# A change to a kernel

A Trainium2 kernel in raw Bass. Each change is traced through the code before it is run; then its result is given, and at the end why.

## The inputs

From the reference program:

~~~python
D_MODEL = 1024
BATCH = 1
SEQ = 512
DEPTH = 2
DEC_BATCH = 8
DEC_SEQ = 1
PAST_LEN = 1024
PAGE_SIZE = 128
N_HEADS = 16
HEAD_DIM = 64
KV_HEADS_A = 4
KV_HEADS_B = 2
G_A = N_HEADS // KV_HEADS_A
G_B = N_HEADS // KV_HEADS_B
IDX_HEADS = 8
IDX_DIM = 64
TOPK_MAX = 256
WINDOW = 128
Q_BLOCK = 128
N_BUCKETS = 32
MAX_DISTANCE = 128
D_FF = 4 * D_MODEL
ALPHA = (2 * DEPTH) ** 0.25
BETA = (8 * DEPTH) ** -0.25
N_A_LAYERS = (DEPTH + 1) // 2
N_B_LAYERS = DEPTH // 2
LN_EPS = 1e-5
NEG = -1e30
ATTN_SCALE = HEAD_DIM ** -0.5
IDX_SCALE = IDX_HEADS ** -0.5 * IDX_DIM ** -0.5
A_SIZES = [N_HEADS * HEAD_DIM, KV_HEADS_A * HEAD_DIM, KV_HEADS_A * HEAD_DIM, IDX_HEADS * IDX_DIM, IDX_DIM, IDX_HEADS]
A_IN = sum(A_SIZES)
A_SPLIT_POINTS = [int(c) for c in np.cumsum(A_SIZES)[:-1]]
B_SIZES = [N_HEADS * HEAD_DIM, KV_HEADS_B * HEAD_DIM, KV_HEADS_B * HEAD_DIM]
B_IN = sum(B_SIZES)
B_SPLIT_POINTS = [int(c) for c in np.cumsum(B_SIZES)[:-1]]
~~~

The reference program's inputs, by name, type and shape:

~~~text
x_prompt: float32 [1, 512, 1024]
x_sample: float32 [8, 1, 1024]
cache_k: float32 [1, 80, 128, 4, 64]
cache_v: float32 [1, 80, 128, 4, 64]
cache_idx_k: float32 [1, 80, 128, 64]
state_win_k: float32 [1, 8, 128, 2, 64]
state_win_v: float32 [1, 8, 128, 2, 64]
page_table: int32 [8, 8]
rel_bias_table: float32 [32, 16]
a_w_in: float32 [1, 1024, 2120]
a_w_out: float32 [1, 1024, 1024]
a_idx_ln_g: float32 [1, 64]
a_idx_ln_b: float32 [1, 64]
b_w_in: float32 [1, 1024, 1280]
b_w_out: float32 [1, 1024, 1024]
b_sink: float32 [1, 16]
ln1_g: float32 [2, 1024]
ln1_b: float32 [2, 1024]
ln2_g: float32 [2, 1024]
ln2_b: float32 [2, 1024]
mlp_w1: float32 [2, 1024, 4096]
mlp_w2: float32 [2, 4096, 1024]
~~~

## The kernel

This version passes the check below. Parts that the changes do not touch are left out, as marked.

~~~python
from contextlib import ExitStack
import math
import numpy as np
import concourse.bass as bass
from concourse import mybir
F32 = mybir.dt.float32
F32R = mybir.dt.float32r
I32 = mybir.dt.int32
BF16 = mybir.dt.bfloat16
ALU = mybir.AluOpType
ACT = mybir.ActivationFunctionType
AXX = mybir.AxisListType.X
P = 128
D = 1024
KT = D // P
SEQ, DB = 512, 8
TOK = SEQ + DB
TG = TOK // 2
NH, HD = 16, 64
PAST, PAGE = 1024, 128
NPG = PAST // PAGE
POOL_PAGES = 80
IDXH = 8
TOPK_P, TOPK_S = 128, 256
NB_, MAXD = 32, 128
ALPHA = (2 * 2) ** 0.25
NEG = -1e30
TAKEN = -3.0e38
EPS = 1e-5
QSCALE = HD ** -0.5
ISCALE = IDXH ** -0.5 * HD ** -0.5
QT = SEQ // P
NATW = HD + IDXH + 256
# ... lines 34 to 37 left out
POOL_LO = (8, 16)
# ... lines 39 to 114 left out
def bucket(dist):
    n = np.maximum(np.asarray(dist), 0)
    exact = NB_ // 2
    nf = np.maximum(n, exact).astype(np.float32)
    large = exact + (np.log(nf / np.float32(exact)) / np.float32(math.log(MAXD / exact))
                     * np.float32(NB_ - exact)).astype(np.int32)
# ... lines 121 to 127 stand in the diff
    i, j = np.arange(P)[:, None], np.arange(P)[None, :]
    c[:, C_ID:C_ID + P] = np.eye(P)
    c[:, C_ONE:C_ONE + P] = 1.0 / D
    c[:, C_CAUS:C_CAUS + P] = np.where(j <= i, 0.0, NEG)
# ... lines 132 to 138 stand in the diff
                        one_hot(P - 1 - np.arange(P))], axis=1)
    return c, np.ascontiguousarray(h)
def digit_steps():
    h = np.tile(np.arange(NH, dtype=np.uint64), DB)
# ... lines 143 to 152 left out
def program(nc, io):
    with ExitStack() as ctx:
# ... lines 155 to 157 left out
        def place(name, shape, dt=F32, at=None):
            n = int(np.prod(shape[1:]))
            if at is None:
                at = words[0]
                words[0] += (n + 7) // 8 * 8
            off = (base + 31) // 32 * 32 + 4 * at
            assert off + 4 * n <= usable, (name, off + 4 * n, usable)
            return nc.alloc_sbuf_tensor_at(name, shape, dt, offset=off)
        def sem(name):
            return ctx.enter_context(nc.semaphore(name))
        UQ = place("UQ", [P, 14, TOK])
        YA = place("YA", [P, KT, TOK], at=6 * TOK)
        SEQS = place("SEQS", [16, 640], at=12 * TOK)
        X32 = place("X32", [P, KT, TOK])
        KVX = place("KVX", [P, 2, NPG, 256], at=14 * TOK)
        xw = words[0]
        XH = place("XH", [P, KT, TOK], F32R)
        XL = place("XL", [P, KT, TOK], F32R)
        KVR = [place(f"KVR{n}", [P, NPG, 256], at=xw + n * KT // 2 * TOK) for n in range(4)]
        BT = place("BT", [P, NH, 512], at=xw + 16640)
        KVB = place("KVB", [P, 4, NPG, 256], at=xw + 16640)
        hw = words[0]
# ... lines 180 to 186 stand in the diff
        PTB = place("PTB", [P, 2, 1024], at=hw + 3072)
        OV = place("OV", [112, 2, 256], at=hw + 4104 + 1032)
        KVI = place("KVI", [P, 2, NPG, 256], at=hw)
        BT0 = place("BT0", [P, NH, P], at=0)
        MK0 = place("MK0", [P, P], BF16, at=hw + 7472)
        DG = place("DG", [P, P], at=hw + 7344)
        PD = place("PD", [P, 1025], at=hw + 4096)
        KW = BT[:, 0:DB, 0:129]
        PBB = place("PBB", [P, 2, 1024], at=0)
        words[0] = xw + 16640 + NH * 512
        KVW = place("KVW", [P, 2, NPG, 256], at=words[0])
        WHI = place("WHI", [P, 2, KT, P], F32R)
        WLO = place("WLO", [P, 2, KT, P], F32R)
# ... lines 200 to 202 left out
        PTD = place("PTD", [P, NPG, P], at=rw)
        WRAW = place("WRAW", [P, 3, KT, P], at=words[0])
        words[0] += 2 * KT * P
        NAT = place("NAT", [P, 5, NATW])
# ... lines 207 to 213 left out
        WN = place("WN", [P, KT, NATW])
        SC = place("SC", [P, 3, 512], at=ww)
        MK12 = place("MK12", [P, 640], BF16, at=ww + 1536)
        MK3 = place("MK3", [P, 512], BF16, at=hw + 7600)
        RS = place("RS", [P, 2, 512], at=ww + 1536)
        VW = place("VW", [P, DB, P], at=ww)
        QBB = place("QBB", [P, DB * 144], at=ww + 1024)
# ... lines 221 to 227 left out
        SQS = place("SQS", [P, TOK], at=ww + 1544)
        SQA = place("SQA", [P, TOK], at=ww + 2064)
# ... lines 230 to 235 stand in the diff
        HHX = place("HHX", [P, 3, 4, TG], F32R, at=0)
        HLX = place("HLX", [P, 3, 4, TG], F32R, at=14 * TOK)
# ... lines 238 to 242 left out
        CST = place("CST", [P, C_END])
# ... lines 244 to 247 left out
        TREP = place("TREP", [NB_, P])
        LNP = place("LNP", [P, 4, 2, KT])
# ... lines 250 to 261 stand in the diff
        KST = place("KST", [P, 5, 6])
        KMV = place("KMV", [P, 5, 2])
# ... lines 264 to 273 left out
        slot_hi = (WHI[:, 0], WHI[:, 1], WQ[:, 0], WK[:, 0],
                   WBT[:, 0:KT, 0:P], WBT[:, 0:KT, P:2 * P])
# ... lines 276 to 282 left out
        PS = ctx.enter_context(nc.psum_tensor("PS", [P, 8, 512], F32))
        PSF = PS[:].rearrange("p a b -> p (a b)")
# ... lines 285 to 298 left out
        toe_out, toe_skew = sem("toe_out"), sem("toe_skew")
        toe_in = [sem(f"toe_in{t}") for t in range(QT)]
# ... lines 301 to 305 left out
        ev_act, ev_dve = sem("ev_act"), sem("ev_dve")
# ... lines 307 to 309 left out
        nat_mm, nat_ev = sem("nat_mm"), sem("nat_ev")
        kstat, ksd, kid = sem("kstat"), sem("ksd"), sem("kid")
# ... lines 312 to 317 stand in the diff
        r_ind, r_dig, ord_in = sem("r_ind"), sem("r_dig"), sem("ord_in")
        wd_ready, wb_ev = sem("wd_ready"), sem("wb_ev")
# ... lines 320 to 338 left out
        z_nat, z_qb, bwin = sem("z_nat"), sem("z_qb"), sem("bwin")
# ... lines 340 to 368 left out
        def load_page(eng, n, pg):
            fetch_page(eng, n, pg, page_number(eng, n, pg))
# ... lines 371 to 406 left out
        def _(sp):
# ... lines 408 to 428 left out
            sp.dma_start(bseq, SEQS[:]).then_inc(toe_out, 16)
# ... lines 430 to 442 left out
            sp.wait_ge(toe_out, 16)
            sp.dma_start(bass.AP(tensor=bskew.tensor, offset=0,
                                 ap=[[NH * SKEW + P // QUART, QUART], [SKEW, NH], [1, 640]]),
                         bass.AP(tensor=bseq.tensor, offset=0,
                                 ap=[[0, QUART], [640, NH], [1, 640]])).then_inc(toe_skew, 16)
            early(POOL_LO[0] // 2, 1)
            sp.wait_ge(toe_skew, 16)
            sp.wait_ge(is_relu, 3 * IDXH)
            sp.wait_ge(ds_mm, 3)
# ... lines 452 to 454 left out
            for u in range(POOL_LO[0] + 2, POOL_LO[1]):
                sp.wait_ge(lo_pool, LO_PIECES * (u - 1 - POOL_LO[0]))
# ... lines 457 to 469 left out
            sp.dma_start(io["vp"], NAT[:, 0:QT, HD + IDXH:NATW]).then_inc(outs, 16)
            sp.dma_start(io["vs"], NAT[0:DB, 4, HD + IDXH:NATW]).then_inc(outs, 16)
# ... lines 472 to 484 left out
            sp.dma_start(io["wkT"], UQ[:, 4, SEQ - P:SEQ]).then_inc(outs, 16)
            sp.dma_start(io["wv"], NAT[:, QT - 1, 0:P]).then_inc(outs, 16)
            later_units(B_IN // 2 + 4)
            for b in range(DB):
                sp.dma_start(VW[P - 1:P, b, :], NAT[b:b + 1, 4, 0:P]).then_inc(vwin_in, 16)
# ... lines 490 to 505 left out
        def _(pool):
            nc.gpsimd.memset(NAT[:, 4, :], 0.0).then_inc(z_nat, 1)
            nc.gpsimd.memset(QB[:], 0.0).then_inc(z_qb, 1)
            pool.wait_ge(pt_in, 16)
            for half in range(2):
                for c in range(4 - half * IDX_SP):
                    for pg in range(NPG):
                        load_index_page(pool, half, c, pg, idx_in)
            def low_part(u, slot):
                pool.wait_ge(hi_done, u + 1)
                for q in range(LO_PIECES):
                    k = slice(q * KT // LO_PIECES, (q + 1) * KT // LO_PIECES)
                    nc.gpsimd.tensor_tensor(WLO[:, slot, k], WRAW[:, slot, k],
                                            WHI[:, slot, k].bitcast(F32),
                                            ALU.subtract).then_inc(lo_pool, 1)
            for n in (6, 7):
# ... lines 522 to 535 stand in the diff
                low_part(u, u % 2)
            pool.wait_ge(bt_back, 16 * 4)
            for h in range(NH):
                nc.gpsimd.tensor_tensor(BT[:, h, 256:512], BT[:, h, 256:512],
                                        CST[:, C_WIN:C_WIN + 2 * P], ALU.add
                                        ).then_inc(bwin, 1)
        @block.tensor
        def _(pe):
            def unit(u, slot, hi, lo, waits=None, apart=False):
                w_hi, w_lo = (RNH, RNL) if apart else (WHI, WLO)
                for k in range(KT):
                    if waits and k in waits:
                        waits[k]()
                    for w, parts in ((w_hi, (hi, lo)), (w_lo, (hi,))):
                        tile = w[:, S1 + k // 4, k % 4, :] if apart else w[:, slot, k, :]
                        for x in parts:
                            for g in range(2):
                                mm = pe.matmul(PS[:, 2 * slot + g, 0:TG], tile,
# ... lines 554 to 556 left out
                    if u == A_OUT - 1 and k == KT // 2 - 1:
                        mm.then_inc(x_used, 1)
                mm.then_inc(unit_done, 1)
# ... lines 560 to 568 left out
            def wait_lo(u):
                if u < POOL_LO[0]:
                    pe.wait_ge(lo_dve, u + 1)
                elif u < POOL_LO[1]:
                    pe.wait_ge(lo_pool, LO_PIECES * (u + 1 - POOL_LO[0]))
                else:
                    pe.wait_ge(lo_dve, u + 1 - LO_SKIP)
            def part(bank, slot, k, g, hi, lo, done=None):
                for w, parts in ((slot_hi[slot], (hi, lo)), (slot_lo[slot], (hi,))):
                    for x in parts:
                        mm = pe.matmul(PS[:, bank, 0:TG], w[:, k, :],
# ... lines 580 to 582 left out
                if k == KT - 1 and done is not None:
                    mm.then_inc(done, 1)
            def first_mean(n, ev):
                pe.wait_ge(ev_dve, ev + 1)
                for g in range(2):
                    mm = pe.matmul(PS[:, 4 + g, 0:TG], ones, YA[:, 0, TG * g:TG * g + TG],
                                   start=True, stop=True)
                mm.then_inc(mp_mm, 1)
# ... lines 591 to 647 left out
            def mlp(n, base, ev_base):
# ... lines 649 to 669 left out
                def sevens(c):
# ... lines 671 to 705 left out
                    def product(p, block, ks):
# ... lines 707 to 711 left out
                        for k in ks:
                            hidden_block(p, block, k)
                            for w, x, first in ((RNH, hi, True), (RNH, lo, False),
                                                (RNL, hi, False)):
                                mm = pe.matmul(PS[:, bank, 0:TG], w[:, at, k, :], x[:, k, :],
                                               start=(first and k == 0), stop=(k == 3 and w is RNL))
                        if ks[-1] == 3:
                            mm.then_inc(unit_done if block in (A12, A22) else prod, 1)
# ... lines 720 to 746 left out
            def prompt_attention(tn, ktile, vtile, between=None, masked=False, ahead=None):
# ... lines 748 to 760 left out
                def logits(i):
# ... lines 762 to 774 left out
                    for e, g, at in tn.heads_at(i):
                        r = slice(HD * e, HD * e + HD)
                        at += tn.logits_at(i)
                        mm = pe.matmul(PSF[:, at:at + w],
# ... lines 779 to 781 left out
                    mm.then_inc(qk_mm, 1)
                def turn(i):
# ... lines 784 to 789 left out
                    for e, g, at in tn.heads_at(i):
                        for o in range(at, at + (hi - lo) * P, P):
                            mm = pe.transpose(PSF[:, 2048 + o:2048 + o + P],
                                              tn.pb[i % 3][:, o:o + P], ident)
                    mm.then_inc(pt_mm, 1)
                def output(i):
# ... lines 796 to 800 left out
                    for kb in range(hi - lo):
                        for e in range(2):
                            probs = tn.ptb[i % 2][:, 512 * e:512 * e + pairs * w].rearrange(
                                "p (g w) -> p g w", w=w)
                            mm = pe.matmul(PS[HD * e:HD * e + HD, 6 + i % 2, 0:pairs * P],
# ... lines 806 to 808 left out
                    mm.then_inc(o_mm, 1)
# ... lines 810 to 826 left out
            for k in range(KT):
                if k % 2 == 0:
                    pe.wait_ge(x_in[k // 2], 32)
                for t in range(5):
                    m = P if t < QT else DB
                    mm = pe.matmul(PS[0:m, t, 0:NATW], X32[:, k, t * P:t * P + m], WN[:, k, :],
                                   start=(k == 0), stop=(k == KT - 1))
                    if k == KT - 1:
                        mm.then_inc(nat_mm, 1)
# ... lines 836 to 841 left out
            items = [(t, h) for t in range(1, QT) for h in range(IDXH)]
            spans = ((0, 512), (512, 1024), (1024, 1025))
            def index_scores(n0, n1):
                for n in range(n0, n1):
                    t, h = items[n]
                    if n >= 4:
                        pe.wait_ge(is_relu, n - 3)
                    r = slice(HD * (h % 2), HD * (h % 2) + HD)
                    pe.matmul(PS[:, 4 + n % 4, 0:(t + 1) * P],
                              UQ[r, h // 2, t * P:(t + 1) * P], KIT[r, 0:(t + 1) * P],
                              start=True, stop=True).then_inc(is_mm, 1)
            def sample_scores():
                pe.wait_ge(is_relu, len(items))
                pe.wait_ge(qib_ready, 1)
# ... lines 856 to 864 stand in the diff
                    pe.wait_ge(ds_relu, n + 1)
                    mm = pe.matmul(PSF[:, 2048 + c0:2048 + c1], WB[:], SR[:, c0:c1],
                                   start=True, stop=True)
                mm.then_inc(ds_sum, 1)
            def digit(slot):
                if slot in SLOT_OF:
                    r = SLOT_OF.index(slot)
                    pe.wait_ge(r_ind, r + 1)
                    pe.matmul(PS[:, 7, r:r + 1], CST[:, C_BLK:C_BLK + P], IND[:],
                              start=True, stop=True).then_inc(r_dig, 1)
            for u in range(STATIC_UNITS):
                if u == 2:
                    pe.wait_ge(kid, 1)
                    for t in range(QT):
                        pe.transpose(PS[:, 4, t * P:(t + 1) * P],
                                     KID[:, t, :, :].rearrange("p a d -> p (a d)"), ident)
                    pe.transpose(PS[:, 5, 0:DB], KID[0:DB, 4, :, :].rearrange("p a d -> p (a d)"),
# ... lines 882 to 888 stand in the diff
                    pe.wait_ge(ev_act, 4)
                if u == 6:
                    sample_scores()
                wait_lo(u)
                if u >= 2:
# ... lines 894 to 901 stand in the diff
                    between = {0: lambda: digit(slot), 4: lambda: digit(slot + 1)}
                unit(u, u % 2, XH, XL, between)
            pe.wait_ge(ds_ev, 1)
            for c0, c1 in spans:
                pe.matmul(PSF[:, 2048 + c0:2048 + c1], TREP[:], ohd[:, c0:c1], start=True,
                          stop=False)
            pe.wait_ge(qb_ready, 1)
            for gp in range(2):
                if gp:
                    pe.wait_ge(qb_ready, 2)
                for quad in (range(0, 4), range(4, 8)):
# ... lines 913 to 915 left out
                    for c0 in (0, 512, 1024):
                        for n in quad:
# ... lines 918 to 920 left out
                            if c0 < 1024:
                                mm = pe.matmul(PSF[r, 2048 + c0:2048 + c0 + 512], q,
# ... lines 923 to 925 left out
                                if gp == 1 and c0 == 512:
                                    mm.then_inc(kv_used, 1)
                            else:
                                mm = pe.matmul(PSF[r, 3072:3073], q,
                                               UQ[:, 4 + gp, SEQ + b:SEQ + b + 1],
                                               start=False, stop=end)
            mm.then_inc(dl_mm, 1)
            def sample_out(b):
                return PS[32 * (b % 4):32 * (b % 4) + NH, 6 + b // 4, 0:256]
            def sample_values():
# ... lines 936 to 947 left out
                for quad in (range(0, 4), range(4, 8)):
                    for b in quad:
                        wait_kv(DB + b)
                    for k in range(NPG):
                        for b in quad:
                            mm = pe.matmul(sample_out(b), PTD[:, k, NH * b:NH * b + NH],
                                           kv_place(DB + b)[:, k, :], start=False,
                                           stop=(k == NPG - 1))
                            if k == NPG - 1:
                                mm.then_inc(kv_used, 1)
            pe.wait_ge(idr_ready, 1)
            def sample_a(i):
                if i == -1:
                    sample_values()
                if i == 0:
                    pe.wait_ge(ov_ev, 2)
                    for q in range(2):
                        for gp in range(2):
                            o = 256 * q + 128 * gp
                            mm = pe.transpose(PS[:, 7, o:o + 112], OV[:, q, gp * P:(gp + 1) * P],
                                              CST[0:112, 0:112])
                    mm.then_inc(do_mm, 1)
# ... lines 970 to 979 left out
            def turn_values():
                for t in range(QT):
                    pe.transpose(PS[:, 4, t * P:(t + 1) * P], UQ[:, 5, t * P:(t + 1) * P], ident)
                pe.transpose(PS[0:DB, 5, 0:P], UQ[:, 5, SEQ:TOK], ident).then_inc(vt_mm, 1)
            def input_tiles(j):
# ... lines 985 to 994 left out
                for k in range(k0, k0 + 4):
                    for w, parts in ((WHI, (XH, XL)), (WLO, (XH,))):
                        for x in parts:
                            for g in range(2):
                                mm = pe.matmul(PS[:, g, 0:TG], w[:, l % 2, k, :],
# ... lines 1000 to 1002 left out
                if k0:
                    mm.then_inc(unit_done, 1)
            def sample_b(i):
                if i == 10:
# ... lines 1007 to 1009 left out
                    for b in range(DB):
                        mm = pe.matmul(PS[:, 1, 0:P], QBB[:, b * P:(b + 1) * P],
                                       KW[:, b, 1:129], start=False, stop=(b == DB - 1))
                    mm.then_inc(dl_mm, 1)
# ... lines 1014 to 1016 left out
                if i == 13:
                    pe.wait_ge(dt_ev, 3)
                    pe.wait_ge(vwin_in, 16 * DB)
                    for b in range(DB):
                        mm = pe.matmul(PS[:, 1, P + b * NH:P + (b + 1) * NH], VW[:, b, :],
                                       PTDB[:, b * NH:(b + 1) * NH], start=True, stop=True)
                    mm.then_inc(do_mm, 1)
# ... lines 1024 to 1046 left out
        def _(act):
# ... lines 1048 to 1055 left out
            def mlp(n, base, ev_base, nxt):
# ... lines 1057 to 1060 left out
                def rectify(c, m, amid=None, after_high=None):
# ... lines 1062 to 1068 left out
                    nc.scalar.activation(RL[:].rearrange("p (g t) -> p g t", g=2),
                                         src, ACT.Relu).then_inc(relu_done, 1)
# ... lines 1071 to 1089 left out
                def start_sums(g, *ks):
# ... lines 1091 to 1093 left out
                    for k in ks:
                        nc.scalar.activation(YA[:, k:k + 2, c], X32[:, k:k + 2, c], ACT.Copy,
                                             scale=float(ALPHA)).then_inc(ya_init, 1)
# ... lines 1097 to 1127 left out
                def first_tiles():
                    pair = 4 * SEVEN * layer
                    def relu(m):
# ... lines 1131 to 1133 left out
                        nc.scalar.activation(RL[:].rearrange("p (g t) -> p g t", g=2),
                                             quad_banks(m), ACT.Relu).then_inc(relu_done, 1)
# ... lines 1136 to 1188 left out
            def last_units(n, b, ev, nxt):
# ... lines 1190 to 1217 left out
                def odd(g, q):
                    c = slice(TG * g, TG * g + TG)
                    act.wait_ge(scaled, 8 * n + 4 * g + q + 1)
                    for k in range(2 * q + even_on_dve(n, g, q), 2 * q + 2):
                        ins = nc.scalar.activation(X32[:, k, c], YA[:, k, c], ACT.Identity,
                                                   scale=LNP[:, n, 0, k:k + 1],
# ... lines 1224 to 1239 left out
                nc.scalar.activation(MP[:].rearrange("p (g t) -> p g t", g=2), PS[:, 4:6, 0:TG],
                                     ACT.Copy, scale=float(KT)).then_inc(mp_ev, 1)
# ... lines 1242 to 1366 left out
            for t in range(5):
                m = P if t < QT else DB
                act.wait_ge(nat_mm, t + 1)
                nc.scalar.activation(NAT[0:m, t, :], PS[0:m, t, 0:NATW], ACT.Copy
                                     ).then_inc(nat_ev, 1)
            act.wait_ge(seq_mm, 1)
            nc.scalar.activation(SEQS[:], PSF[0:16, 3072:3072 + 640], ACT.Copy
                                 ).then_inc(seq_ev, 1)
# ... lines 1375 to 1404 stand in the diff
                else:
                    nc.scalar.activation(UQ[:, u, :].rearrange("p (g t) -> p g t", g=2),
                                         banks(u % 2), ACT.Copy, scale=QSCALE
                                         ).then_inc(ev_act, 1)
                if u == 2:
                    act.wait_ge(kit_mm, 1)
                    nc.scalar.activation(KIT[:, 0:512], PS[:, 4, :], ACT.Copy
                                         ).then_inc(kit_ev, 1)
                    nc.scalar.activation(KIT[:, 512:520], PS[:, 5, 0:DB], ACT.Copy
# ... lines 1414 to 1421 stand in the diff
                    act.dma_start(io["kis"], KID[0:DB, 4, 0, :]).then_inc(outs, 16)
                if u == 8:
                    act.wait_ge(outs, 16 * 2)
                    act.wait_ge(ikn_ready, 1)
                    with act.Fori(0, 4) as pg:
                        load_page(act, 12, pg)
                if 6 <= u < 8:
                    with act.Fori(4 * (u % 2), 4 * (u % 2) + 4) as pg:
                        load_page(act, 2, pg)
            nc.scalar.activation(PNEW[0:1, 0:1], EPSC[0:1, :], ACT.Exp)
            load_values(act, 2, numbers)
            def load_bias(t):
                c0, c1 = 384 - P * t, 512 - P * t
# ... lines 1435 to 1474 left out
            for j in range(4):
                act.wait_ge(unit_done, B_IN + j + 1)
                nc.scalar.activation(UQ[:, 4 + j, :].rearrange("p (g t) -> p g t", g=2),
                                     quad_banks(j), ACT.Copy,
                                     scale=QSCALE if j >= 2 else 1.0).then_inc(ev_act, 1)
# ... lines 1480 to 1483 left out
            nc.scalar.activation(NAT[0:DB, 4, 0:P], PS[0:DB, 5, 0:P], ACT.Copy).then_inc(vt_ev, 1)
            def query_evict(j):
                if j % 2 and j < 12:
                    l = 4 + j // 2
                    act.wait_ge(unit_done, B_IN + l + 1)
                    nc.scalar.activation(UQ[:, 4 + l, :].rearrange("p (g t) -> p g t", g=2),
                                         banks(0), ACT.Copy, scale=QSCALE).then_inc(ev_act, 1)
# ... lines 1491 to 1514 left out
        def _(dve):
# ... lines 1516 to 1521 left out
            def low_part(u, slot):
                if isinstance(u, int):
                    dve.wait_ge(hi_done, u + 1)
                V.tensor_tensor(WLO[:, slot], WRAW[:, slot], WHI[:, slot].bitcast(F32),
                                ALU.subtract).then_inc(lo_dve, 1)
            def banks(slot):
                return PS[:, 2 * slot:2 * slot + 2, 0:TG]
            def mlp(n, base, ev_base, nxt):
# ... lines 1530 to 1617 left out
                def weight_sum(sv, p, block):
# ... lines 1619 to 1628 left out
                    elif block == S1:
                        dve.wait_ge(s_sum, 3 * q + 1)
                        V.tensor_tensor(SRAW[:].rearrange("p s k m -> p s (k m)"),
                                        WRAW[:, 1:3, 0:4].rearrange("p s k m -> p s (k m)"),
                                        a22.rearrange("p (o k) m -> p o (k m)", o=1).broadcast_to(
                                            [P, 2, 4 * P]), ALU.add).then_inc(s_sum, 1)
# ... lines 1635 to 1653 left out
                def take(sv, p, block):
# ... lines 1655 to 1658 left out
                    if block in (A12, A22):
                        to = YA[:, 2 * p + (block == A22), :].rearrange("p (g t) -> p g t", g=2)
                    else:
                        to = SUM1[:, p:p + 1, :] if block == A11 else SUM56[:, p]
# ... lines 1663 to 1729 left out
                for m in range(8):
# ... lines 1731 to 1738 left out
                    if m < len(steps):
                        if m:
                            dve.wait_ge(comb, 7 * layer + m)
                        to, more = steps[m]
                        V.tensor_tensor(to, to, more, ALU.add).then_inc(comb, 1)
# ... lines 1744 to 1746 left out
            def last_units(n, b, ev, residual, nxt):
# ... lines 1748 to 1764 left out
                def tile(k, pre):
# ... lines 1766 to 1768 left out
                    V.tensor_tensor(ya, ya, banks(k % 2), ALU.add).then_inc(ev_dve, 1)
# ... lines 1770 to 1778 left out
                def add_y(k, c):
                    dve.wait_ge(ys_done, sums[0])
                    V.tensor_tensor(YS[:, c], YS[:, c], YA[:, k, c], ALU.add).then_inc(ys_done, 1)
                    sums[0] += 1
                squares = [9 * n]
                def add_square(src, c, done):
# ... lines 1785 to 1787 left out
                    V.tensor_tensor(SQS[:, c], SQS[:, c], src, ALU.add).then_inc(sqs_done, 1)
# ... lines 1789 to 1837 left out
                if residual:
                    V.scalar_tensor_tensor(out=halves(YA[:, 0, :]), in0=halves(X32[:, 0, :]),
                                           scalar=float(ALPHA), in1=banks(0), op0=ALU.mult,
                                           op1=ALU.add).then_inc(ev_dve, 1)
# ... lines 1842 to 1855 left out
                V.tensor_tensor(YS[:], YA[:, 0, :], YA[:, 1, :], ALU.add).then_inc(ys_done, 1)
# ... lines 1857 to 1933 left out
            def prompt_attention(tn, sink, between=None, split=None):
                n0 = tn.n0
                def softmax_in(i):
# ... lines 1937 to 1945 left out
                    for j, (e, g, at) in enumerate(tn.heads_at(i)):
                        off = 384 - t * P + lo * P
                        h = b_heads(p + g)[e] if sink else a_heads(p + g)[e]
                        add = BT[:, h, off:off + w] if t or sink else BT0[:, h, :]
                        lg = tn.logits_at(i) + at
                        ins = V.tensor_tensor_reduce(out=tn.pb[i % 3][:, at:at + w],
                                                     in0=PSF[:, lg:lg + w], in1=add,
                                                     scale=1.0, scalar=TAKEN,
# ... lines 1954 to 1997 left out
                for i in range(tn.N + 1):
# ... lines 1999 to 2008 left out
                    if between:
                        between(i)
# ... lines 2011 to 2019 left out
            for u in range(2):
                low_part(u, u)
# ... lines 2022 to 2030 stand in the diff
            after(ins)
            for t in range(5):
# ... lines 2033 to 2038 left out
            def over_d(ap):
                return ap.rearrange("p (t o) -> p t o", o=1).broadcast_to([P, 5, HD])
            def over_t(ap):
                return ap.rearrange("p (o d) -> p o d", o=1).broadcast_to([P, 5, HD])
            after(V.tensor_tensor(z, NAT[:, :, 0:HD], over_d(KMV[:, :, 0]), ALU.subtract))
            after(V.tensor_tensor(z, z, over_d(KSD[:]), ALU.mult))
            after(V.tensor_tensor(z, z, over_t(IGB[:, 0, :]), ALU.mult))
            after(V.tensor_tensor(z, z, over_t(IGB[:, 1, :]), ALU.add))
            V.tensor_copy(KID[:, :, 1, :], z).then_inc(kid, 1)
            def sample_queries():
                dve.wait_ge(kit_ev, 2)
                dve.wait_ge(idx_in, 16 * NPG * (8 - IDX_SP))
                dve.wait_ge(idx_sp, 16 * NPG * IDX_SP)
                for half in range(2):
                    r = slice(HD * half, HD * half + HD)
                    ins = V.tensor_copy(
                        IK[r, :, 1024:1025],
                        KIT[r, SEQ:TOK].rearrange("p (c s) -> p c s", s=2)[:, :, half:half + 1])
# ... lines 2057 to 2063 stand in the diff
                            "p f (c s) -> p c s f", s=2)
                        ins = V.tensor_copy(qv[HD * half:HD * half + HD, :, 8 * half + par:
                                               8 * half + par + 8:2][:, :, 0:4], src[:, :, half, :])
                ins.then_inc(qib_ready, 1)
            items = [(t, h) for t in range(1, QT) for h in range(IDXH)]
            for u in range(2, 6):
# ... lines 2070 to 2080 stand in the diff
                if h == 0:
                    ins = V.tensor_scalar(SC[:, t - 1, 0:w], RS[:, n % 2, 0:w], wi, None, ALU.mult)
                else:
                    ins = V.scalar_tensor_tensor(out=SC[:, t - 1, 0:w], in0=RS[:, n % 2, 0:w],
                                                 scalar=wi, in1=SC[:, t - 1, 0:w],
# ... lines 2086 to 2092 stand in the diff
                after(V.scalar_tensor_tensor(out=d, in0=d, scalar=float(ISCALE), in1=caus,
                                             op0=ALU.mult, op1=ALU.add))
            V.tensor_copy(MK0[:], caus).then_inc(top_p, 1)
            left = [(t, i, half) for t in range(1, QT) for i in range(TOPK_P // 8)
                    for half in range(2)]
            def prompt_halves(count):
                for _ in range(min(count, len(left))):
# ... lines 2100 to 2105 stand in the diff
                    if i == TOPK_P // 8 - 1:
                        to_mask(sc, masks[t]).then_inc(top_p, 1)
            def prompt_rounds(count):
                prompt_halves(2 * count)
            def count_from(src, junk, r, threshold):
# ... lines 2111 to 2117 stand in the diff
                if r:
                    after(V.tensor_tensor(TB[:, 1:2], TB[:, 0:1], HSB[:, r:r + 1], ALU.bitwise_xor))
                count_from(DS[:], MSK[:], r, TF[:, 1:2] if r else HSF[:, 0:1])
                prompt_rounds(1)
# ... lines 2122 to 2141 left out
            for i in range(STEPS):
                r = DIGITS + i
                if i:
                    after(V.tensor_tensor(TF[:, 1:2], TF[:, 0:1], HSF[:, r:r + 1], ALU.add))
                count_from(MSK[:], DS[:], r, TF[:, 1:2] if i else HSF[:, r:r + 1])
                prompt_rounds(1 if i else 2)
                dve.wait_ge(r_dig, r + 1)
                if i:
                    after(V.scalar_tensor_tensor(out=TF[:, 0:1], in0=PS[:, 7, r:r + 1],
                                                 scalar=STEP[i], in1=TF[:, 0:1], op0=ALU.mult,
                                                 op1=ALU.add))
                else:
                    after(V.tensor_scalar(TF[:, 0:1], PS[:, 7, r:r + 1], STEP[0], None, ALU.mult))
# ... lines 2155 to 2161 stand in the diff
                for gp in range(2):
                    for e in range(2):
                        r = slice(HD * e, HD * e + HD)
                        k0, k1 = max(j0 - 4 * gp, 0), min(j1 - 4 * gp, 4)
                        if k0 < k1:
                            o = gp * 136 + 4 * e
                            src = UQ[r, 6 + 4 * gp + k0:6 + 4 * gp + k1, SEQ:TOK].rearrange(
                                "p j b -> p b j")
                            ins = V.tensor_copy(qv[r, :, o + k0:o + k1], src)
                return ins
            dve.wait_ge(ev_act, 10)
            queries(0, 4).then_inc(qb_ready, 1)
            dve.wait_ge(ev_act, A_OUT - 1)
# ... lines 2175 to 2181 stand in the diff
                    after(V.tensor_tensor_reduce(out=PD[:], in0=logits, in1=MSK[:], scale=1.0,
                                                 scalar=TAKEN, op0=ALU.add, op1=ALU.max,
# ... lines 2184 to 2189 left out
            def sample_normalise(n, probs, sink):
                dve.wait_ge(d_exp, n)
                if sink:
                    after(V.tensor_tensor(DST[:, 2:3], DST[:, 2:3], DST[:, 3:4], ALU.add))
# ... lines 2194 to 2223 left out
            dve.wait_ge(bwin, NH)
# ... lines 2225 to 2228 left out
            def sample_b(i):
                if i == 2:
                    V.memset(QBB[:], 0.0).then_inc(z_qb, 1)
# ... lines 2232 to 2235 left out
                if i == 9:
                    dve.wait_ge(ev_act, A_OUT + 10)
                    dve.wait_ge(z_qb, 3)
# ... lines 2239 to 2340 left out
~~~

## The check

Each version is built for the chip and then run in the instruction-level simulator with its race detector on. The run must end, and the outputs must be finite and agree with the reference within bounds. A version can fail by a data race, a semaphore race, a deadlock, NaN or inf, wrong values, a read of memory that it has not written, or a refusal by the build. The simulator fills memory that was never written with NaN and refuses most reads of bytes that still belong to an earlier tile.

## Change 1, to the kernel above

~~~diff
--- before.py
+++ after.py
@@ -121,7 +121,7 @@
     return np.where(n < exact, n, np.minimum(large, NB_ - 1))
 def one_hot(dist):
     return (np.arange(NB_)[:, None] == bucket(dist)[None, :]).astype(np.float32)
-C_ID, C_ONE, C_CAUS, C_WIN, C_WD, C_BLK, C_SAM, C_END = 0, 128, 256, 384, 640, 704, 832, 840
+C_ID, C_ONE, C_CAUS, C_WIN, C_WD, C_BLK, C_SAM, C_END = 0, 128, 256, 384, 640, 768, 896, 904
 H_SEQ, H_DEC, H_WIN, H_END = 0, 640, 640 + 1025, 640 + 1025 + 128
 def constants():
     c = np.zeros((P, C_END), np.float32)
@@ -132,7 +132,8 @@
     dist = i + P - np.arange(2 * P)[None, :]
     c[:, C_WIN:C_WIN + 2 * P] = np.where((dist >= 0) & (dist < P), 0.0, NEG)
     for b in range(DB):
-        c[b, C_WD + 8 * b:C_WD + 8 * b + 8] = 1.0
+        at = C_WD + 32 * (b // 2) + 8 * (b % 2)
+        c[b, at:at + IDXH] = 1.0
         c[NH * b:NH * b + NH, C_SAM + b] = 1.0
         c[NH * b + 1:NH * b + NH, C_BLK + NH * b:C_BLK + NH * b + NH] = 1.0
     h = np.concatenate([one_hot(511 - np.arange(640)), one_hot(PAST - np.arange(PAST + 1)),
@@ -180,7 +181,7 @@
         HH = place("HH", [P, KT, TOK], F32R)
         HL = place("HL", [P, KT, TOK], F32R)
         IK = place("IK", [P, 4, 1025], at=hw)
-        SR = place("SR", [HD, 1025], at=hw + 4104)
+        SR = place("SR", [P, 1025], at=hw + 4104)
         ORD = place("ORD", [P, 1025], at=hw + 4104)
         QB = place("QB", [P, 2176], at=hw + 4104 + 1032)
         PB = place("PB", [P, 3, 1024], at=hw)
@@ -230,6 +231,7 @@
         SQB = place("SQB", [P, TOK], at=rw + TOK)
         WQ = place("WQ", [P, 2, KT, P], F32R, at=0)
         WK = place("WK", [P, 2, KT, P], F32R, at=kw)
+        RS3 = place("RS3", [P, IDXH - 1, TOK], at=7 * TOK)
         WBT = place("WBT", [P, NH, 512], F32R, at=xw + 16640)
         RNH = place("RNH", [P, 8, 4, P], F32R, at=xw + 16640)
         RNL = place("RNL", [P, 8, 4, P], F32R, at=xw + 16640 + 8 * 512)
@@ -250,12 +252,12 @@
         IGB = place("IGB", [P, 2, HD])
         SNK = place("SNK", [P, NH])
         SND = place("SND", [P, 1])
-        WB = place("WB", [HD, P])
+        WB = place("WB", [P, P])
         HSF = place("HSF", [P, 16])
         TF = place("TF", [P, 4])
         CNT = place("CNT", [P, 1])
         IND = place("IND", [P, 1])
-        WD = place("WD", [DB, HD])
+        WD = place("WD", [DB, P])
         PT = place("PT", [1, 64], I32)
         EPSC = place("EPSC", [P, 1])
         TBL = place("TBL", [P, 1])
@@ -312,6 +314,7 @@
         kit_mm, kit_ev = sem("kit_mm"), sem("kit_ev")
         seq_mm, seq_ev = sem("seq_mm"), sem("seq_ev")
         is_mm, is_relu, is_acc = sem("is_mm"), sem("is_relu"), sem("is_acc")
+        is_scaled, is_pool = sem("is_scaled"), sem("is_pool")
         qib_ready, ikn_ready = sem("qib_ready"), sem("ikn_ready")
         ds_mm, ds_relu, ds_sum = sem("ds_mm"), sem("ds_relu"), sem("ds_sum")
         ds_ev = sem("ds_ev")
@@ -522,14 +525,23 @@
                 for pg in range(NPG):
                     load_page(pool, n, pg)
             numbers = page_numbers(pool, 1, V_HALF + V_LATE)
-            pool.wait_ge(ds_mm, 3)
-            nc.gpsimd.memset(QB[:], 0.0).then_inc(z_qb, 1)
-            for pg in range(4):
-                load_page(pool, 3, pg)
+            def add_heads(h0, h1):
+                for h in range(h0, h1):
+                    pool.wait_ge(is_scaled, h + 1)
+                    if h > 1:
+                        pool.wait_ge(is_pool, h - 1)
+                    nc.gpsimd.tensor_tensor(SC[:, 2, :], SC[:, 2, :], RS3[:, h - 1, 0:SEQ], ALU.add
+                                            ).then_inc(is_pool, 1)
+            add_heads(1, 4)
             for u in range(POOL_LO[0], A_OUT):
                 low_part(u, u % 2)
-                if u < POOL_LO[0] + 4:
-                    load_page(pool, 3, 4 + u - POOL_LO[0])
+                if u == POOL_LO[0]:
+                    add_heads(4, IDXH)
+                    nc.gpsimd.memset(QB[:], 0.0).then_inc(z_qb, 1)
+                else:
+                    for pg in range(2 * (u - POOL_LO[0] - 1), 2 * (u - POOL_LO[0])):
+                        if pg < NPG:
+                            load_page(pool, 3, pg)
             load_first_values(pool, 1, numbers)
             load_values(pool, 1, numbers)
             for u in range(A_OUT, POOL_LO[1]):
@@ -856,9 +868,9 @@
                 pe.wait_ge(ikn_ready, 1)
                 for c0, c1 in spans:
                     for c in range(4):
-                        mm = pe.matmul(PSF[0:HD, 2048 + c0:2048 + c1],
-                                       QB[:, HD * c:HD * c + HD], IK[:, c, c0:c1],
-                                       start=(c == 0), stop=(c == 3))
+                        r = slice(32 * c, 32 * c + 32)
+                        mm = pe.matmul(PSF[r, 2048 + c0:2048 + c1], QB[:, r], IK[:, c, c0:c1],
+                                       start=True, stop=True)
                     mm.then_inc(ds_mm, 1)
             def sample_sums():
                 for n, (c0, c1) in enumerate(spans):
@@ -882,7 +894,7 @@
                                  CST[0:DB, 0:DB])
                     pe.wait_ge(wd_ready, 1)
                     pe.wait_ge(seq_ev, 1)
-                    pe.transpose(PS[0:HD, 6, 0:DB], WD[:], CST[0:DB, 0:DB]).then_inc(kit_mm, 1)
+                    pe.transpose(PS[:, 6, 0:DB], WD[:], CST[0:DB, 0:DB]).then_inc(kit_mm, 1)
                 if u == 5:
                     pe.wait_ge(kit_ev, 2)
                     pe.wait_ge(wb_ev, 1)
@@ -894,8 +906,8 @@
                     pe.wait_ge(ev_act, u - 1)
                 slot = 2 * (u - 6)
                 if u == 5:
-                    between = {k: (lambda k=k: index_scores(3 * k, 3 * k + 3))
-                               for k in range(KT)}
+                    between = {k: (lambda k=k: index_scores(4 * k, 4 * k + 4))
+                               for k in range(len(items) // 4)}
                 elif u == 6:
                     between = {2: sample_sums}
                 else:
@@ -1375,30 +1387,42 @@
             act.wait_ge(kstat, 1)
             nc.scalar.activation(KSD[:], KMV[:, :, 1], ACT.Sqrt, bias=EPSC[:]).then_inc(ksd, 1)
             items = [(t, h) for t in range(1, QT) for h in range(IDXH)]
+            def weigh_last_tile():
+                act.wait_ge(is_relu, 3 * IDXH)
+                for h in range(IDXH):
+                    x = RS3[:, h - 1, 0:SEQ] if h else SC[:, 2, :]
+                    nc.scalar.activation(x, x, ACT.Copy, scale=NAT[:, 3, HD + h:HD + h + 1]
+                                         ).then_inc(is_scaled, 1)
             for u in range(STATIC_UNITS):
                 if u == 5:
                     for n, (t, h) in enumerate(items):
                         act.wait_ge(is_mm, n + 1)
-                        if n >= 2:
+                        if 2 <= n < 2 * IDXH:
                             act.wait_ge(is_acc, n - 1)
-                        nc.scalar.activation(RS[:, n % 2, 0:(t + 1) * P],
-                                             PS[:, 4 + n % 4, 0:(t + 1) * P], ACT.Relu
+                        if n == 2 * IDXH:
+                            act.wait_ge(toe_out, 16)
+                        to = (RS[:, n % 2, 0:(t + 1) * P] if t < 3 else
+                              RS3[:, h - 1, 0:SEQ] if h else SC[:, 2, :])
+                        nc.scalar.activation(to, PS[:, 4 + n % 4, 0:(t + 1) * P], ACT.Relu
                                              ).then_inc(is_relu, 1)
                 if u == 6:
                     numbers = page_numbers(act, 2, V_HALF + V_LATE)
                     for n, (c0, c1) in enumerate(((0, 512), (512, 1024), (1024, 1025))):
                         act.wait_ge(ds_mm, n + 1)
-                        nc.scalar.activation(SR[:, c0:c1], PSF[0:HD, 2048 + c0:2048 + c1],
+                        nc.scalar.activation(SR[:, c0:c1], PSF[:, 2048 + c0:2048 + c1],
                                              ACT.Relu).then_inc(ds_relu, 1)
                     act.wait_ge(ds_sum, 1)
                     nc.scalar.activation(DS[:], PSF[:, 2048:2048 + 1025], ACT.Copy,
                                          scale=float(ISCALE)).then_inc(ds_ev, 1)
                     act.dma_start(ORD[:], io["ord"]).then_inc(ord_in, 16)
+                    weigh_last_tile()
                 if u == A_OUT - 1:
                     load_first_values(act, 2, numbers)
                 act.wait_ge(unit_done, u + 1)
                 if u + 2 < A_OUT:
                     high_part(u + 2, u % 2)
+                if u >= 7:
+                    act.wait_ge(is_pool, min(u - 6, IDXH - 1))
                 if u < 6:
                     nc.scalar.activation(UQ[:, u, :].rearrange("p (g t) -> p g t", g=2),
                                          banks(u % 2), ACT.Copy).then_inc(ev_act, 1)
@@ -1414,8 +1438,8 @@
                                          ).then_inc(kit_ev, 1)
                     nc.scalar.activation(
                         WB[:].rearrange("p (b h) -> p b h", b=DB),
-                        PS[0:HD, 6, 0:DB].rearrange("p (b o) -> p b o", o=1).broadcast_to(
-                            [HD, DB, NH]), ACT.Copy).then_inc(wb_ev, 1)
+                        PS[:, 6, 0:DB].rearrange("p (b o) -> p b o", o=1).broadcast_to(
+                            [P, DB, NH]), ACT.Copy).then_inc(wb_ev, 1)
                 if u == 3:
                     act.wait_ge(kid, 1)
                     act.dma_start(io["kip"], KID[:, 0:QT, 0, :]).then_inc(outs, 16)
@@ -2022,9 +2046,9 @@
             dve.wait_ge(nat_ev, 5)
             dve.wait_ge(cst_in, 16 * 10)
             V.tensor_copy(IDR[:], ident).then_inc(idr_ready, 1)
-            V.tensor_tensor(WD[:].rearrange("p (b h) -> p b h", b=DB),
-                            NAT[0:DB, 4:5, HD:HD + IDXH].broadcast_to([DB, DB, IDXH]),
-                            CST[0:DB, C_WD:C_WD + HD].rearrange("p (b h) -> p b h", b=DB),
+            V.tensor_tensor(WD[:].rearrange("p (b h) -> p b h", h=IDXH),
+                            NAT[0:DB, 4:5, HD:HD + IDXH].broadcast_to([DB, P // IDXH, IDXH]),
+                            CST[0:DB, C_WD:C_WD + P].rearrange("p (b h) -> p b h", h=IDXH),
                             ALU.mult).then_inc(wd_ready, 1)
             for t in range(5):
                 ins = V.bn_stats(KST[:, t, :], NAT[:, t, 0:HD])
@@ -2057,7 +2081,7 @@
                 ins.then_inc(ikn_ready, 1)
                 dve.wait_ge(z_qb, 1)
                 dve.wait_ge(ev_act, 4)
-                qv = QB[:, 0:320].rearrange("p (c x) -> p c x", x=80)
+                qv = QB[:, 0:P].rearrange("p (c x) -> p c x", x=32)
                 for half in range(2):
                     for par in range(2):
                         src = UQ[HD * par:HD * par + HD, 0:4, SEQ:TOK].rearrange(
@@ -2070,11 +2094,7 @@
                 low_part(u, u % 2)
             def to_mask(sc, mask):
                 return V.tensor_scalar(mask, sc, -2.0e38, NEG, ALU.is_gt, ALU.mult)
-            for n, (t, h) in enumerate(items):
-                if n == 8:
-                    low_part(6, 0)
-                if n == 16:
-                    sample_queries()
+            for n, (t, h) in enumerate(items[:2 * IDXH]):
                 dve.wait_ge(is_relu, n + 1)
                 w = (t + 1) * P
                 wi = NAT[:, t, HD + h:HD + h + 1]
@@ -2086,7 +2106,11 @@
                                                  op0=ALU.mult, op1=ALU.add)
                 ins.then_inc(is_acc, 1)
                 dve.wait_ge(is_acc, n + 1)
-            for t in range(1, QT):
+            sample_queries()
+            low_part(6, 0)
+            def finish_scores(t):
+                if t == 3:
+                    dve.wait_ge(is_pool, IDXH - 1)
                 V.tensor_scalar(SC[:, t - 1, 0:t * P], SC[:, t - 1, 0:t * P], float(ISCALE), None,
                                 ALU.mult)
                 d = SC[:, t - 1, t * P:(t + 1) * P]
@@ -2100,6 +2124,8 @@
                     t, i, half = left.pop(0)
                     sc = SC[:, t - 1, 0:(t + 1) * P]
                     if half == 0:
+                        if i == 0:
+                            finish_scores(t)
                         after(V.max(MX8[:], sc))
                         continue
                     after(V.match_replace(sc, MX8[:], sc, TAKEN))
@@ -2111,7 +2137,7 @@
                 after(V.tensor_scalar(junk, src, threshold, None, ALU.is_ge, ALU.add,
                                       accum_out=CNT[:]))
                 V.tensor_scalar(IND[:], CNT[:], TOPK_S - 0.5, None, ALU.is_ge).then_inc(r_ind, 1)
-            prompt_rounds(10)
+            prompt_rounds(5)
             low_part(7, 1)
             dve.wait_ge(ds_ev, 1)
             for r in range(DIGITS):
@@ -2155,7 +2181,7 @@
             V.tensor_scalar(MSK[:], MSK[:], TF[:, 0:1], NEG, ALU.is_lt, ALU.mult
                             ).then_inc(mask_done, 1)
             dve.wait_ge(mask_done, 1)
-            prompt_rounds(5)
+            prompt_rounds(7)
             dve.wait_ge(z_qb, 2)
             qv = QB[:].rearrange("p (b x) -> p b x", x=272)
             def queries(j0, j1):
@@ -2175,7 +2201,7 @@
             queries(4, 7)
             dve.wait_ge(ev_act, A_OUT)
             queries(7, 8).then_inc(qb_ready, 1)
-            prompt_rounds(5)
+            prompt_rounds(8)
             def sample_max(n, logits, sink):
                 dve.wait_ge(dl_mm, n)
                 if n == 1:
~~~

### Trace

1. Hunks, in order.
 - Constants: `C_BLK`, `C_SAM`, `C_END` move up by 64, and the sample-weight mask becomes 128 wide.
 - `SR`, `WB` and `WD` reach 128 partitions or columns.
 - `RS3` is new, over words 7*TOK onward.
 - Semaphores `is_scaled` and `is_pool` are new.
 - Pool: `add_heads` is added, the `QB` memset moves later, and the pages of n=3 are redistributed.
 - PE: the sample scores go to four 32-partition column strips, the `WD` transpose is wider, and `index_scores` goes four per k.
 - ACT: the last tile's relus go to `RS3`/`SC[:, 2]`, `weigh_last_tile` is added, evictions wait on `is_pool`, and `SR` and `WB` are wider.
 - DVE: `WD` layout, `qv` stride 32, 16 items instead of 24, `sample_queries` moved, `finish_scores` lazy, and rounds 5/7/8 for 10/5/5.

2. Constants. `C_WD` = 640 plus 128 gives 768 = `C_BLK`, then 896, then 904. Sample b sits at 32*(b//2)+8*(b%2): b=0 at 0, b=3 at 40, b=7 at 104. The `WD` product has shape [8, 16, 8] on all three operands. `CST` and `WD` each grow 64 words, 512 bytes in all. The full total cannot be formed because several places are left out.

3. Do the weights meet the right scores? `qv = QB[:, 0:P]` with x=32 puts chunk c, half s, head h at column 32c+8s+h. The largest slice, half=1 par=1, is 9:17:2, giving 9, 11, 13, 15. The new key is `KIT` column (c s), so b = 2c+s. `WD` has that b at 32c+8s+h. The layouts agree. Columns 16 to 31 of each strip are zero from the first memset, so SR is relu(0) there and `WB` is also zero.

4. Sample matmuls. `PSF[r, ...]` with r = 32c..32c+32 takes `QB[:, r]` (K=128, M=32). Per the Trainium skill's PSUM page, the zero region is bank × written quadrant. So `start=True` in strip 1 does not clear strip 0, and each strip has a single matmul. Column tiles at 0/32/64/96 are legal starting partitions. The four strips use full rows, so they are not different row tiles. `ds_mm` sits on c=3, and matmuls complete in program order. All 128 rows of banks 4, 5 and 6 in the spans are written before ACT reads them.

5. `WB`: `pe.transpose(PS[:, 6, 0:DB], WD[:], ...)` turns 8×128 into 128×8 after `wd_ready` and `seq_ev`. ACT then broadcasts [128, 8, 16] into the 128-wide `WB`. `SR` ends at hw+5129 and `QB` starts at hw+5136, so they stay apart. The `ORD` DMA over `SR` is still issued after `ds_sum`.

6. `RS3` starts at word 3640 and is 7*520 words, ending at 7280 = 14*TOK. Slot h-1 is exactly `UQ[:, 6+h]`. `SEQS` is at 6240..6880, inside slots 5 and 6. Does its DMA still read when relu writes? `if n == 2 * IDXH: act.wait_ge(toe_out, 16)` comes before every t=3 write, and the bseq DMA carries that increment. SP reaches it ahead of its waits on `is_relu`, so those waits do not form a cycle. `YA` also overlaps, but its printed uses belong to later phases. Index queries are in UQ 0..3, outside `RS3`.

7. Eviction against pool reads. Unit 7 writes UQ 7 = slot 0, read by the add for h=1; the wait is `is_pool` 1. Unit 10 waits 4, and slot 3 is h=4. Unit 13 waits min(7, 7) = 7, and slot 6 is h=7. Unit 6 writes UQ 6, outside `RS3`. Each reader is finished first.

8. Relu stream. For n=2..15 ACT waits `is_acc` n-1, at most 14; DVE supplies 16. For n≥16 there is no `RS` slot to protect. PE asks `is_relu` n-3, which ACT supplies without DVE. Banks are 4+n%4, while unit 5 uses banks 2 and 3. k=0..5 times four is 24 items.

9. `weigh_last_tile` is in place. `is_relu` 24 orders it after the relus. It also reads `NAT[:, 3, HD+h]`, which ACT wrote itself; is that write complete? DVE waits `nat_ev` 5 before the statistics, and ACT then waits `kstat` 1, so a semaphore path covers the read. ScalarE takes a [128,1] pointer scale per the Trainium skill, and x is fp32 SBUF. Whether the builder restricts Copy with such a scale is not shown; a [P,1] scale is printed only with Identity. A small build risk remains.

10. Pool adds. h=1 waits `is_scaled` 2, so `SC[:, 2]` scaled (1) and slot 0 scaled (2) are both complete. h=2 waits 3 and `is_pool` 1; h=7 waits 8 and `is_pool` 6. The wait between consecutive adds gives the read-after-write order. All operands are SBUF fp32 [128, 512], legal for GpSimd.

11. `QB` memset without `ds_mm`: can PE still be reading? It follows `add_heads(4, 8)`, hence `is_scaled` 8. ACT issues that scaling after waiting `ds_mm` 3 and `ds_sum`. The same chain covers page loads of n=3. DVE writes queries only after `z_qb` 2. Pages: u=9 gives 0,1; u=12 gives 6,7; u=13 is cut by `pg < NPG`. All eight are loaded, since the queries at `A_OUT - 1` for head pairs 4..6 imply `A_OUT` = 14.

12. Cycle test. PE at u=6 waits `is_relu` 24 and `qib_ready`. DVE reaches `sample_queries` after 16 items, needing loaded pages, `kit_ev`, `z_qb` 1 and `ev_act` 4, none from unit 6. Unit 6 needs `lo_dve` 7; `low_part(6, 0)` follows and needs `hi_done` 7 from ACT's u=4 trip. Unit 6 runs `sample_sums`, ACT gets `ds_sum`, scales, then does `high_part(8)` after unit 6. Pool adds 1..3, does `low_part(8)`, then adds 4..7. ACT at u=7..13 waits only on those adds. No edge returns to unit 7 or later.

13. DVE waits `is_pool` 7 only in `finish_scores(3)`, at round 33 of the top-k. Pool reaches 7 from ACT's u=6 trip alone, so PE's `digit` waits cannot close a loop through it. Tiles 1 and 2 are finished by their own accumulations. `low_part(7, 1)` comes after 5 rounds with `hi_done` 8 from ACT's u=5 trip.

14. Lazy finish. It runs once per t, at i=0 half=0, before `V.max`; the last operation is wrapped in `after`. `MK12` over `RS` is written only after t=1 completes, with `RS` reads past. Rounds 5+7+8 equal 10+5+5, so none are lost. Multiply then add rounds much like the former fused operation.

15. Weighing. The riskiest new access is relu and scaling data in UQ 7..13. It is closed ahead by `act.wait_ge(toe_out, 16)` and behind by `act.wait_ge(is_pool, min(u - 6, IDXH - 1))`. What remains is the Copy with pointer scale, the unseen space total and overlays in omitted lines. The forecast is that the version passes.

Verdict before the run: it passes the check (chance of passing: 82 in 100).

### Result

The version passed the check. It also gave the right result on a Trainium2 chip.

## Why change 1 passed

A near version failed with a data race:

~~~text
RaceCondition: Single-core race (core 0)
WRITE(UQ_49) without proper synchronization with prior op READ(RS3_109) which is Pool instruction #73, but this WRITE is only synchronized with Pool instructions through #72.
Prior Instruction I-2347 :  PL TensorTensor wait:S[is_pool]>=1 out=[dt.float32@SC_91_set+1024:[[1536, 128], [1, 512]]] in=[dt.float32@SC_91_set+1024:[[1536, 128], [1, 512]], dt.float32@RS3_109_set+512:[[3584, 128], [1, 512]]] op=AluOpType.add  update:S[is_pool]++1
[cut]
~~~

From that version to this one:

~~~diff
--- before.py
+++ after.py
@@ -232,5 +232,5 @@
         WQ = place("WQ", [P, 2, KT, P], F32R, at=0)
         WK = place("WK", [P, 2, KT, P], F32R, at=kw)
-        RS3 = place("RS3", [P, IDXH - 1, 4 * P], at=7 * TOK)
+        RS3 = place("RS3", [P, IDXH - 1, TOK], at=7 * TOK)
         WBT = place("WBT", [P, NH, 512], F32R, at=xw + 16640)
         RNH = place("RNH", [P, 8, 4, P], F32R, at=xw + 16640)
@@ -531,5 +531,5 @@
                     if h > 1:
                         pool.wait_ge(is_pool, h - 1)
-                    nc.gpsimd.tensor_tensor(SC[:, 2, :], SC[:, 2, :], RS3[:, h - 1, :], ALU.add
+                    nc.gpsimd.tensor_tensor(SC[:, 2, :], SC[:, 2, :], RS3[:, h - 1, 0:SEQ], ALU.add
                                             ).then_inc(is_pool, 1)
             add_heads(1, 4)
@@ -1391,5 +1391,5 @@
                 act.wait_ge(is_relu, 3 * IDXH)
                 for h in range(IDXH):
-                    x = RS3[:, h - 1, :] if h else SC[:, 2, :]
+                    x = RS3[:, h - 1, 0:SEQ] if h else SC[:, 2, :]
                     nc.scalar.activation(x, x, ACT.Copy, scale=NAT[:, 3, HD + h:HD + h + 1]
                                          ).then_inc(is_scaled, 1)
@@ -1403,5 +1403,5 @@
                             act.wait_ge(toe_out, 16)
                         to = (RS[:, n % 2, 0:(t + 1) * P] if t < 3 else
-                              RS3[:, h - 1, :] if h else SC[:, 2, :])
+                              RS3[:, h - 1, 0:SEQ] if h else SC[:, 2, :])
                         nc.scalar.activation(to, PS[:, 4 + n % 4, 0:(t + 1) * P], ACT.Relu
                                              ).then_inc(is_relu, 1)
~~~

The riskiest point is the reuse of `RS3` as `UQ` rows 7 to 13, where the waits of the evictions must match the slots. `RS3 = place("RS3", [P, IDXH - 1, TOK], at=7 * TOK)` gives the slots the pitch of `UQ`, 520 words, so slot h-1 is exactly `UQ[:, 6+h]`. The eviction's `act.wait_ge(is_pool, min(u - 6, IDXH - 1))` then waits for the one add that reads that row.

With `4 * P` the pitch was 512. Slot 1 covered words 4152 to 4664, while `UQ[:, 7]` covers 3640 to 4160, so they shared 8 words. Unit 7 waits only for `is_pool` 1, the h=1 add. The message names a read of `RS3` at offset 512 with a partition step of 3584 = 7*512, waiting `is_pool` >= 1. That is the h=2 add, #73, while the write is ordered only through #72. The row written is not printed; `UQ[:, 7]` is likely.

The rule comes from the code and the message: a write must be ordered after every reader of every byte it covers. With pitch `TOK`, the slice `0:SEQ` keeps each operand 512 wide and leaves 8 words of each slot unread.

The trace in hindsight. The forecast was right. Step 6 decided it ("Slot h-1 is exactly `UQ[:, 6+h]`"), and step 7 matched the waits to it. Recounted, unit 7 waits 1, unit 10 waits 4 and unit 13 waits 7, each the add of its own slot.

Step 12 is false in "ACT at u=7..13 waits only on those adds": ACT also waits `unit_done` u+1 on each trip and, at u=8, `outs` 32 and `ikn_ready` 1. DVE raises `ikn_ready` before unit 6 and the two `outs` copies start at u=3, so no cycle follows.

Step 8 is false in "which ACT supplies without DVE": for n=2..15 the relu that raises `is_relu` first waits for `is_acc`, which DVE raises. No cycle follows, since those accumulations wait only for `is_relu` and for DVE's own earlier work.

The pass settles the doubt in steps 9 and 15 about `ACT.Copy` with a [P,1] scale, and the space total. The chip run also gave the right result.

To carry over. When a scratch buffer is laid over rows that are later overwritten one by one under a counted wait, compare the two row pitches in words and check that each row overlaps only the slots whose readers its wait count covers.
